# A change to a kernel

A Trainium2 kernel in Tile. Each change is traced through the code before it is run; then its result is given, and at the end why.

## The inputs

From the reference program:

~~~python
D_MODEL = 1024
BATCH = 1
SEQ = 512
DEPTH = 2
CTX_LEN = 256
GRID_W = 64
EPS = 1e-6
F32 = jnp.float32
ATT_HEADS = 8
ATT_KV_HEADS = 2
ATT_GROUP = ATT_HEADS // ATT_KV_HEADS
HEAD_DIM = 64
WINDOW = 128
WBLK = 128
ROPE_BASE = 10000.0
ROPE_AXIS_DIM = HEAD_DIM // 2
ROPE_FREQS = ROPE_AXIS_DIM // 2
GLA_HEADS = 4
GLA_DK = 64
GLA_DV = 128
GLA_RANK = 16
GLA_TAU = 16.0
RET_HEADS = 4
RET_DK = 64
RET_DV = 128
CHUNK = 64
N_BRANCH = 3
BRANCH_W = ATT_HEADS * HEAD_DIM
D_FF = 2816
CONV_W = 3
IN_SIZES = (
    ATT_HEADS * HEAD_DIM, ATT_KV_HEADS * HEAD_DIM, ATT_KV_HEADS * HEAD_DIM,
    GLA_HEADS * GLA_DK, GLA_HEADS * GLA_DK, GLA_HEADS * GLA_DV, GLA_HEADS * GLA_DV,
    2 * GLA_RANK,
    RET_HEADS * RET_DK, RET_HEADS * RET_DK, RET_HEADS * RET_DV, RET_HEADS * RET_DV,
    N_BRANCH * D_MODEL,
)
D_IN = sum(IN_SIZES)
kernel_name = 'hybrid_parallel_mixer_dit'
_drawn_inputs = setup_inputs
def setup_inputs(seed: int = 0) -> dict:
    key = jax.random.key(seed)
    ks = jax.random.split(key, 24)
    D = D_MODEL
    def nrm(k, shape, scale):
        return jax.random.normal(k, shape, F32) * scale
    ret_base = jnp.log(-jnp.log(1.0 - 2.0 ** (-5.0 - jnp.arange(RET_HEADS, dtype=F32))))
    return {
        'x': nrm(ks[0], (BATCH, SEQ, D), 1.0),
        'c': nrm(ks[1], (BATCH, D), 1.0),
        'ctx': nrm(ks[2], (BATCH, CTX_LEN, D), 1.0),
        'c_ctx': nrm(ks[3], (D,), 1.0),
        'ada_w': nrm(ks[4], (DEPTH, D, 6 * D), 0.5 * D ** -0.5),
        'ada_b': nrm(ks[5], (DEPTH, 6 * D), 0.02),
        'norm1_g': 1.0 + nrm(ks[6], (DEPTH, D), 0.05),
        'norm2_g': 1.0 + nrm(ks[7], (DEPTH, D), 0.05),
        'w_in': nrm(ks[8], (DEPTH, D, D_IN), D ** -0.5),
        'attn_q_norm_g': 1.0 + nrm(ks[9], (DEPTH, HEAD_DIM), 0.05),
        'attn_k_norm_g': 1.0 + nrm(ks[10], (DEPTH, HEAD_DIM), 0.05),
        'attn_sink': nrm(ks[11], (DEPTH, ATT_HEADS), 0.5),
        'gla_gate_w': nrm(ks[12], (DEPTH, 2, GLA_RANK, GLA_HEADS * GLA_DK), GLA_RANK ** -0.5),
        'gla_gate_b': nrm(ks[13], (DEPTH, 2, GLA_HEADS * GLA_DK), 0.1),
        'gla_out_norm_g': 1.0 + nrm(ks[14], (DEPTH, GLA_DV), 0.05),
        'ret_log_decay': ret_base[None, None, :] + nrm(ks[15], (DEPTH, 2, RET_HEADS), 0.1),
        'ret_out_norm_g': 1.0 + nrm(ks[16], (DEPTH, RET_DV), 0.05),
        'w_branch': nrm(ks[17], (DEPTH, N_BRANCH, BRANCH_W, D), BRANCH_W ** -0.5),
        'w_out': nrm(ks[18], (DEPTH, D, D), D ** -0.5),
        'ffn_up': nrm(ks[19], (DEPTH, D, 2 * D_FF), D ** -0.5),
        'ffn_conv_w': nrm(ks[20], (DEPTH, CONV_W, 2 * D_FF), CONV_W ** -0.5),
        'ffn_conv_b': nrm(ks[21], (DEPTH, 2 * D_FF), 0.02),
        'ffn_down': nrm(ks[22], (DEPTH, D_FF, D), D_FF ** -0.5),
    }
def setup_inputs(seed=0):
    import zlib
    import numpy as np
    out = dict(_drawn_inputs(seed))
    spreads = {}
    factors = {'attn_q_norm_g': 8.0,
     'attn_k_norm_g': 8.0,
     'attn_sink': 8.0,
     'gla_gate_b': 7.836,
     'gla_out_norm_g': 7.313,
     'ret_out_norm_g': 7.05,
     'ffn_conv_b': 6.754,
     'norm2_g': 2.982}
    for name, (base, spread) in spreads.items():
        noise = np.random.default_rng([zlib.crc32(name.encode()), seed]).standard_normal(out[name].shape)
        drawn = base * np.exp(spread * noise) if base else spread * noise
        out[name] = jnp.asarray(drawn.astype(out[name].dtype))
    for name, factor in factors.items():
        out[name] = (out[name] * factor).astype(out[name].dtype)
    return out
~~~

## The kernel

This version passes the check below. Parts that the changes do not touch are left out, as marked.

~~~python
# ... lines 1 to 4 stand in the diff
from concourse import mybir
F32 = mybir.dt.float32
F32R = mybir.dt.float32r
AF = mybir.ActivationFunctionType
ALU = mybir.AluOpType
AX = mybir.AxisListType
PSUM = bass.MemoryType.PSUM
DRAM = bass.MemoryType.DRAM
L, D, KD = 2, 1024, 8
TL, TC = 512, 256
TA = TL + TC
# ... lines 16 to 18 left out
BIG = 3.0e38
NEG = -1.0e30
# ... lines 21 to 29 stand in the diff
SML = {}
_n = 0
for _name, _w in [("cc", 16), ("adab", 96), ("n1g", 16), ("n2g", 16), ("qg", 2), ("kg", 2),
                  ("sink", 16), ("gng", 2), ("rng", 2), ("reta", 16), ("retb", 8), ("retc", 8),
# ... lines 34 to 37 left out
def constants():
# ... lines 39 to 54 left out
    cos, sin = np.cos(ang).astype(f), np.sin(ang).astype(f)
# ... lines 56 to 68 left out
    con = np.concatenate([np.asarray(c[k], f) for k in CON], 1)
    ret = np.concatenate([np.maximum(i - j, 0), np.maximum(j - i, 0),
                          np.broadcast_to(i + 1, (128, 128)), np.broadcast_to(128 - i, (128, 128))], 1)
    return np.ascontiguousarray(con, f), np.ascontiguousarray(ret, f)
def pack(a):
    A = {k: np.asarray(v) for k, v in a.items()}
# ... lines 75 to 77 left out
    def units(w):
        K, N = w.shape
        return w.reshape(K // 128, 128, N // 128, 128).transpose(2, 1, 0, 3)
    def rows(v, n=128):
        return np.broadcast_to(v, (n,) + v.shape).reshape(n, -1)
    r = {}
    r["x0"] = kp(np.concatenate([A["x"][0].T, A["ctx"][0].T], 1))
    con, ret = constants()
# ... lines 86 to 97 left out
    s["reta"] = rows(rd)
    pr = rd.reshape(2, 2, 2, 2)
    s["retb"] = np.concatenate([rows(pr[..., 0], 64), rows(pr[..., 1], 64)], 0)
    s["retc"] = np.concatenate([rows(rd[:, 0], 64), rows(rd[:, 1], 64)], 0)
# ... lines 102 to 108 stand in the diff
    r["win"] = np.stack([units(main[l]) for l in range(L)])
    r["wga"] = np.stack([kp(wi[l, :, g0:g0 + 32]) for l in range(L)])
    gw = np.zeros((2, 33, 512), f)
    gw[:, 0:16, 0:256] = A["gla_gate_w"][:, 0]
# ... lines 113 to 117 left out
    r["wbr"] = np.stack([np.stack([units(wb[l, z]) for z in range(3)]) for l in range(L)])
    r["wo"] = np.stack([units(A["w_out"][l]) for l in range(L)])
    r["up"] = np.stack([units(A["ffn_up"][l]) for l in range(L)])
    r["dn"] = np.stack([units(A["ffn_down"][l]) for l in range(L)])
# ... lines 122 to 128 stand in the diff
def shape(k):
    return SHAPES[k]
U_AQ, U_AK, U_AV, U_GQ, U_GK, U_GV, U_GR = 0, 4, 5, 6, 8, 10, 14
U_RQ, U_RK, U_RV, U_RG, U_MG = 18, 20, 22, 26, 30
SWAP = [(i + 16) % 32 for i in range(32)]
FNEXT = {4: 5, 5: 0, 0: 1, 1: 2, 2: 3}
# ... lines 135 to 140 stand in the diff
        self.dbg = dbg or {}
        P = lambda **k: ctx.enter_context(tc.tile_pool(**k))
        self.cp = P(name="cp", bufs=1)
# ... lines 144 to 156 stand in the diff
        return self.sp.tile(list(shape), dt, name=name or f"slot{k}", tag=f"s{k}")
    def pg(self):
        return self.pp.tile([128, 1024], F32, name="pg", tag="pg", bufs=2)
    def psS(self):
        return self.pp.tile([128, 1024], F32, name="ps", tag="ps", bufs=1)
    def pm(self):
        return self.pp.tile([128, 512], F32, name="pm", tag="pm", bufs=2)
    def c(self, name, a=0, b=None):
        lo, hi = CON[name]
        return self.con[:, lo + a: (hi if b is None else lo + b)]
    def s(self, name, a, b=None):
        lo, _ = SML[name]
        return self.sml[:, lo + a: lo + (a + 1 if b is None else b)]
# ... lines 170 to 172 left out
    def weights(self, src, nk, m=128):
        nc = self.nc
        raw = self.wp.tile([128, 8, 128], F32, name="raw", tag="raw", bufs=2)
        hi = self.wp.tile([128, 8, 128], F32R, name="whi", tag="whi", bufs=2)
        lo = self.wp.tile([128, 8, 128], F32R, name="wlo", tag="wlo", bufs=2)
# ... lines 178 to 183 left out
    def product(self, ps, w, nk, h, cols, m=128):
# ... lines 185 to 190 left out
    def split(self, src, hi, lo, eng=None):
        nc = self.nc
        nc.scalar.activation(out=hi, in_=src, func=AF.Copy)
        (eng or nc.vector).tensor_tensor(out=lo, in0=src, in1=hi.bitcast(F32), op=ALU.subtract)
    def setup(self):
        nc, i = self.nc, self.i
# ... lines 197 to 203 stand in the diff
        self.cs = self.cp.tile([128, 8, 32], F32, name="cs")
        nc.vector.memset(self.cs, 0.0)
        nc.scalar.activation(out=self.cs[:, :, 0:2], in_=self.s("cc", 0, 16).rearrange("p (k v) -> p k v", v=2),
                             func=AF.Silu)
        self.mod = [self.cp.tile([128, 48, 2], F32, name=f"mod{l}") for l in range(L)]
        self.nsink = self.cp.tile([128, 16], F32, name="nsink")
        nc.vector.tensor_scalar(out=self.nsink, in0=self.s("sink", 0, 16), scalar1=-1.0, scalar2=None, op0=ALU.mult)
        self.lg = self.cp.tile([128, 32], F32, name="lgam")
# ... lines 212 to 232 stand in the diff
        ps = self.psS()
        for k in range(8):
            sq = self.t3("sq")
            nc.scalar.activation(out=sq[:, 0:ncol], in_=x(k), func=AF.Square)
            g = k % 4
            for lo, hi in segs:
                nc.tensor.matmul(ps[32 * g:32 * g + 32, lo:hi], self.c("ones32"), sq[:, lo:hi],
                                 start=(k < 4), stop=(k >= 4))
        part = self.t3("part")
# ... lines 242 to 245 left out
        ssq = self.smp.tile([128, 8], F32, name="ssq", tag="nsm")
        for t in range(nt):
            p = pt if t < 4 else pt2
            nc.tensor.transpose(p[:, (t % 4) * 128:(t % 4) * 128 + 128], part[:, t * 128:t * 128 + 128], self.c("ident"))
        for t0, p in ((0, pt), (4, pt2)):
            n = min(nt - t0, 4)
            if n > 0:
                nc.vector.tensor_reduce(
                    out=ssq[:, t0:t0 + n],
                    in_=p[:, 0:n * 128].rearrange("p (t g r) -> p t g r", g=4, r=32)[:, :, :, 0],
                    axis=AX.X, op=ALU.add)
        rs = self.smp.tile([128, 8], F32, name="rs", tag="nsm")
        nc.scalar.activation(out=rs[:, 0:nt], in_=ssq[:, 0:nt], func=AF.Sqrt, scale=1.0 / D, bias=self.epsD[:, 0:1])
        nc.vector.reciprocal(out=rs[:, 0:nt], in_=rs[:, 0:nt])
# ... lines 260 to 282 stand in the diff
        ps = self.pg()
        self.product(ps, w, 8, h, cols)
        return ps
    def rope(self, dst, src, eng=None):
        nc = self.nc
        sw = self.t2("sw")
        nc.vector.stream_shuffle(out=sw, in_=src, mask=SWAP)
        t = self.t2("rt")
# ... lines 291 to 304 stand in the diff
        qc = A if nq > 512 else A[:1]
        QS = [self.slot(k, [128, 4, TA], F32R, name=f"QS{k}") for k in range(2)]
        KK = self.slot(2, [128, 2, 2, TA], F32R, name="KK")
        Va = self.cp.tile([128, 6, 128], F32, name="Va", tag="Va", bufs=1)
        ssp = self.psS()
        qsb = []
        for n, u in enumerate([U_AK] + list(range(U_AQ, U_AQ + 4))):
            isk = u == U_AK
# ... lines 313 to 319 stand in the diff
                                    scalar2=None, op0=ALU.mult)
            if isk:
                rk = self.head_rs(l, [sq], hi, 64.0 * EPS, 1.0)
                kb = self.psS()
# ... lines 324 to 338 left out
            else:
                n = u - U_AQ
                self.rope(raw[:, 0:TL], raw[:, 0:TL])
                for par in range(2):
                    a, b = 64 * par, 64 * (1 - par)
                    hd = 2 * n + par
                    q = QS[hd // 4][:, hd % 4]
                    nc.scalar.activation(out=q[a:a + 64, 0:hi], in_=raw[a:a + 64, 0:hi], func=AF.Copy)
# ... lines 347 to 358 stand in the diff
        ps = self.psS()
        for u, sq in enumerate(sqs):
            for lo in range(0, ncol, 512):
                hi = min(lo + 512, ncol)
                nc.tensor.matmul(ps[32 * u:32 * u + 32, lo:hi], self.c("hsel"), sq[:, lo:hi], start=True, stop=True)
        part = self.t3("part")
# ... lines 365 to 367 left out
        for t0 in range(0, nt, 4):
# ... lines 369 to 371 left out
            for t in range(t0, t0 + m):
                nc.tensor.transpose(p[:, (t - t0) * w:(t - t0) * w + w], part[0:w, t * 128:t * 128 + 128],
                                    self.c("ident")[0:w, 0:w])
            nc.scalar.activation(
                out=rs[:, t0:t0 + m, 0:nu, :],
                in_=p[:, 0:m * w].rearrange("p (t u r) -> p t u r", u=nu, r=32)[:, :, :, 0:2],
# ... lines 378 to 387 stand in the diff
        for t in range(nt):
            lat = t < 4
# ... lines 390 to 393 left out
            W = nb * 128 + 256
            blocks = list(range(k0, k1)) + [4, 5]
            ts = slice(t * 128, t * 128 + 128)
# ... lines 397 to 403 stand in the diff
                    ps = self.psS()
                    for a in range(2):
                        if nb:
                            nc.tensor.matmul(ps[:, c0:512], q, KK[:, a, kv, k0 * 128:k1 * 128], start=(a == 0), stop=(a == 1))
                        nc.tensor.matmul(ps[:, 512:768], q, KK[:, a, kv, 512:768], start=(a == 0), stop=(a == 1))
                    S = ps[:, c0:768]
# ... lines 410 to 412 left out
                    else:
                        if t == 3:
                            nc.vector.tensor_tensor(out=ps[:, c0:c0 + 128], in0=ps[:, c0:c0 + 128], in1=self.c("band", 0, 128), op=ALU.add)
                            nc.vector.tensor_reduce(out=m0, in_=S, axis=AX.X, op=ALU.max)
                        else:
                            mk = self.c("band", 0, 640) if t > 0 else self.c("band", 128, 640)
                            nc.vector.tensor_tensor_reduce(out=S, in0=S, in1=mk, op0=ALU.add, op1=ALU.max,
# ... lines 420 to 429 stand in the diff
                nc.scalar.activation(out=st[:, 3, :], in_=st[:, 3, :], func=AF.Exp)
                nc.vector.tensor_tensor(out=st[:, 2, :], in0=st[:, 2, :], in1=st[:, 3, :], op=ALU.add)
                nc.vector.reciprocal(out=st[:, 4, :], in_=st[:, 2, :])
# ... lines 433 to 439 stand in the diff
                        nc.tensor.transpose(pt[:, n * 128:n * 128 + 128], pr[n][:, b * 128:b * 128 + 128], self.c("ident"))
                    T = self.t2("PT")
                    if b % 2:
                        nc.vector.tensor_copy(out=T, in_=pt)
                    else:
                        nc.scalar.activation(out=T, in_=pt, func=AF.Copy)
# ... lines 446 to 455 stand in the diff
        qc = A if nq > 512 else A[:1]
        nqc = qc[-1][1]
        gqk = self.slot(4, [128, 2, 2, TA], name="gqk")
        gv = self.slot(3, [128, 6, 512], name="gv")
        ga = self.cp.tile([33, TA], F32, name="ga", tag="ga", bufs=1)
        w = self.weights(self.i["wga"][l], 8, m=32)
        ps = self.pg()
        self.product(ps, w, 8, h, A, m=32)
        nc.vector.memset(ga[32:33, :], 1.0)
        nc.scalar.activation(out=ga[0:32, :], in_=ps[0:32, 0:TA], func=AF.Copy)
        gw = self.cp.tile([33, 512], F32, name="gw", tag="gd", bufs=1)
        nc.sync.dma_start(out=gw, in_=self.i["gw"][l])
# ... lines 468 to 484 stand in the diff
        og = self.dp.tile([6, 128, 512], F32, name=f"og{l}")
        ssq = self.smp.tile([128, 6, 4], F32, name="gss", tag="oss", bufs=1)
        nc.vector.memset(S[0:64, 4], 0.0)
        nc.vector.memset(S[64:128, 5], 0.0)
        for t in FORDER:
            ts = slice(t * 128, t * 128 + 128)
# ... lines 491 to 498 left out
            nc.tensor.matmul(p[:, 0:256], self.c("tsf"), lg[:, t, 0:256], start=True, stop=True)
            nc.tensor.matmul(p[:, 256:512], self.c("tsb"), lg[:, t, 256:512], start=True, stop=True)
# ... lines 501 to 504 left out
                nc.tensor.transpose(pk[:, pa * 128:pa * 128 + 128], gqk[:, 1, pa, ts], self.c("ident"))
# ... lines 506 to 510 left out
            ke = self.t2("ke")
            nc.vector.tensor_tensor(
                out=ke.rearrange("p (h d c) -> p h d c", h=4, d=2),
                in0=e.rearrange("p (d h c) -> p h d c", h=4, d=2),
# ... lines 515 to 521 stand in the diff
                nc.vector.scalar_tensor_tensor(out=d, in0=S[64:128, t, hd, :], scalar=E[64:128, t, hd, 1:2], in1=d,
                                               op0=ALU.mult, op1=ALU.add)
        order = FORDER if nq > 512 else FORDER[2:]
        for t in order:
            ts = slice(t * 128, t * 128 + 128)
# ... lines 527 to 530 left out
                    nc.tensor.matmul(p[:, o:o + 128], lg[:, t, o:o + 128], self.c("tcb" if d else "tcf"), start=True, stop=True)
# ... lines 532 to 535 left out
            for src, ee, dst, eng in ((0, ec, qs, nc.vector), (1, en, ks, nc.gpsimd)):
                for d in range(2):
                    for par in range(2):
                        r = slice(64 * par, 64 * par + 64)
                        eng.tensor_tensor(
                            out=dst[64 * d:64 * d + 64].rearrange("p (pa par t) -> p par pa t", pa=2, par=2)[:, par],
# ... lines 542 to 547 stand in the diff
                    r = slice(64 * d, 64 * d + 64)
                    nc.tensor.matmul(ps[:, 512 * d + 128 * hd:512 * d + 128 * hd + 128],
                                     ks[r, 128 * hd:128 * hd + 128], qs[r, 128 * hd:128 * hd + 128], start=True, stop=True)
            at, ab = self.t2("at"), self.t2("ab")
            for d, dst in ((0, at), (1, ab)):
                nc.vector.scalar_tensor_tensor(
                    out=dst.rearrange("p (h t) -> p h t", h=4),
                    in0=ps[:, 512 * d:512 * d + 512].rearrange("p (h t) -> p h t", h=4), scalar=BIG,
                    in1=self.c("mkb" if d else "mkf").unsqueeze(1).to_broadcast([128, 4, 128]),
                    op0=ALU.min, op1=ALU.mult)
            nc.gpsimd.tensor_tensor(out=at, in0=at, in1=ab, op=ALU.add)
# ... lines 559 to 566 stand in the diff
        for hd in range(4):
            nc.tensor.matmul(p[:, 128 * hd:128 * hd + 128], ke[:, 128 * hd:128 * hd + 128],
# ... lines 569 to 575 left out
    def out_tile(self, t, at, qs, sc, v, og, ssq):
        nc = self.nc
        p = self.pm()
        for hd in range(4):
# ... lines 580 to 585 left out
        sq = self.t2("osq")
        nc.scalar.activation(out=sq, in_=p, func=AF.Square)
        nc.vector.tensor_reduce(out=ssq[:, t, :], in_=sq.rearrange("p (h v) -> p h v", h=4), axis=AX.X, op=ALU.add)
    def ret_cols(self, l, h, nq):
        nc = self.nc
        A = [(0, 512), (512, 768)]
        qc = A if nq > 512 else A[:1]
        nqc = qc[-1][1]
        rqk = self.slot(0, [128, 2, 2, TA], name="rqk")
        rv = self.slot(1, [128, 6, 512], name="rv")
        for n in range(4):
# ... lines 597 to 603 stand in the diff
                ps = self.unit(l, u0 + p, h, cols)
# ... lines 605 to 611 stand in the diff
        nc.sync.dma_start(out=rc[:, 0:512], in_=self.i["rcon"])
        ga = lambda d, hd: self.lg[:, 8 * l + 4 * d + hd:8 * l + 4 * d + hd + 1]
        Dt = self.cp.tile([128, 4, 128], F32, name="Dt", tag="gd", bufs=1)
# ... lines 615 to 618 left out
        for d, dst in ((0, Dt), (1, tmp.rearrange("p (h t) -> p h t", h=4))):
            for hd in range(4):
                nc.scalar.activation(out=dst[:, hd, :], in_=rc[:, 128 * d:128 * d + 128], func=AF.Exp, scale=ga(d, hd))
            nc.vector.tensor_tensor(out=dst, in0=dst, in1=self.c("mkb" if d else "mkf").unsqueeze(1).to_broadcast([128, 4, 128]), op=ALU.mult)
        nc.vector.tensor_tensor(out=Dt, in0=Dt, in1=tmp.rearrange("p (h t) -> p h t", h=4), op=ALU.add)
        for d in range(2):
            for pa in range(2):
                j = 16 + 4 * l + 2 * d + pa
                nc.scalar.activation(out=qt[:, d, pa, :], in_=rc[:, 256 + 128 * d:384 + 128 * d], func=AF.Exp,
                                     scale=self.lg[:, j:j + 1])
        nc.vector.tensor_tensor(out=kt.rearrange("p h d -> p d h"), in0=self.c("pos").rearrange("p (d h) -> p d h", d=2),
                                in1=self.lg[:, 8 * l:8 * l + 8].rearrange("p (d h) -> p d h", d=2), op=ALU.mult)
# ... lines 631 to 638 stand in the diff
        ssq = self.smp.tile([128, 6, 4], F32, name="rss", tag="rss", bufs=1)
        nc.vector.memset(S[0:64, 4], 0.0)
        nc.vector.memset(S[64:128, 5], 0.0)
        for t in FORDER:
            ts = slice(t * 128, t * 128 + 128)
            pk = self.pm()
            for pa in range(2):
                nc.tensor.transpose(pk[:, pa * 128:pa * 128 + 128], rqk[:, 1, pa, ts], self.c("ident"))
            ke = self.t2("ke")
            nc.vector.tensor_tensor(
                out=ke.rearrange("p (h d c) -> p h d c", h=4, d=2),
# ... lines 650 to 656 stand in the diff
                nc.vector.scalar_tensor_tensor(out=d, in0=S[64:128, t, hd, :], scalar=sd[64:128, hd:hd + 1], in1=d,
                                               op0=ALU.mult, op1=ALU.add)
        order = FORDER if nq > 512 else FORDER[2:]
        for t in order:
            ts = slice(t * 128, t * 128 + 128)
# ... lines 662 to 669 left out
            for hd in range(4):
                r = slice(64 * (hd % 2), 64 * (hd % 2) + 64)
                o = 512 * (hd % 2) + 128 * (hd // 2)
                nc.tensor.matmul(p[:, o:o + 128], rqk[r, 1, hd // 2, ts], rqk[r, 0, hd // 2, ts], start=True, stop=True)
            at = self.t2("at")
            hv = lambda v: v.rearrange("p (pa par t) -> p par pa t", pa=2, par=2)
# ... lines 676 to 696 stand in the diff
        rs = self.smp.tile([128, 6, 4], F32, name="ors", tag="ors", bufs=1)
        nc.scalar.activation(out=rs[:, 0:nt], in_=ssq[:, 0:nt], func=AF.Sqrt, scale=1.0 / 128, bias=self.epsD[:, 0:1])
        nc.vector.reciprocal(out=rs[:, 0:nt], in_=rs[:, 0:nt])
        for t in range(nt):
            ts = slice(t * 128, t * 128 + 128)
            o = self.t2("ol")
            nc.sync.dma_start(out=o, in_=og[t])
            ov = o.rearrange("p (h v) -> p h v", h=4)
            nc.vector.tensor_tensor(out=ov, in0=ov, in1=rs[:, t].unsqueeze(2).to_broadcast([128, 4, 128]), op=ALU.mult)
            p = self.pm()
            for hd in range(4):
                nc.tensor.transpose(p[:, 128 * hd:128 * hd + 128], ov[:, hd, :], self.c("ident"))
            y = self.t2("y")
            for hd in range(4):
# ... lines 711 to 717 stand in the diff
        for d in range(8):
            ps = self.unit(l, U_MG + 8 * z + d, h, cols)
            sg = self.t3("sg")
            nc.scalar.activation(out=sg[:, 0:n], in_=ps[:, 0:n], func=AF.Tanh, scale=0.5)
            w = self.weights(self.i["wbr"][l, z, d], 4)
            ps = self.pg()
            self.product(ps, w, 4, y, cols)
            m = M[d // 4][:, d % 4, 0:n]
            if z == 0:
                nc.vector.scalar_tensor_tensor(out=m, in0=sg[:, 0:n], scalar=1.0, in1=ps[:, 0:n], op0=ALU.add, op1=ALU.mult)
# ... lines 728 to 733 stand in the diff
            nc.vector.scalar_tensor_tensor(out=X(d)[:, lo:hi], in0=ps[:, lo:hi], scalar=gate(d, v), in1=xin[:, lo:hi],
                                           op0=ALU.mult, op1=ALU.add)
    def layer(self, l, x, xd):
        nc = self.nc
        A = [(0, 512), (512, 768)]
        last = l == L - 1
# ... lines 740 to 770 stand in the diff
            self.split(M[k // 4][:, k % 4, 0:nq], mh[:, k, 0:nq], ml[:, k, 0:nq])
        mod = self.mod[l]
        g1 = self.smp.tile([128, 8, 2], F32, name="g1", tag="g1")
        nc.vector.tensor_scalar(out=g1, in0=mod[:, 16:24, :], scalar1=0.5, scalar2=None, op0=ALU.mult)
        Xs = [self.slot(k, [128, 4, TA], name=f"X{k}") for k in (1, 3)]
        X = lambda k: Xs[k // 4][:, k % 4, :]
        for d in range(8):
            w = self.weights(self.i["wo"][l, d], 8)
            ps = self.pg()
            self.product(ps, w, 8, lambda k, part: (mh if part == 0 else ml)[:, k, :], cols)
            xin = self.t3("xin")
# ... lines 782 to 787 stand in the diff
            al = [self.slot(k, [128, 4, TA], F32R, name=f"al{k}") for k in (4, 5)]
            for t in range(t0, t1):
                ab = []
                for half in range(2):
# ... lines 792 to 795 left out
                    acc = self.t3("acc")
                    cw = lambda j: self.s("cw", 132 * l + 3 * u + j)
                    nc.scalar.activation(out=acc[:, 0:nq], in_=ps[:, 0:nq], func=AF.Identity, scale=cw(1),
                                         bias=self.s("cb", 44 * l + u))
                    for lo, hi in cols:
                        nc.vector.scalar_tensor_tensor(out=acc[:, lo + 1:hi], in0=ps[:, lo:hi - 1], scalar=cw(0),
                                                       in1=acc[:, lo + 1:hi], op0=ALU.mult, op1=ALU.add)
                        nc.vector.scalar_tensor_tensor(out=acc[:, lo:hi - 1], in0=ps[:, lo + 1:hi], scalar=cw(2),
                                                       in1=acc[:, lo:hi - 1], op0=ALU.mult, op1=ALU.add)
                    ab.append(acc)
# ... lines 806 to 811 stand in the diff
                w = self.weights(self.i["dn"][l, d, :, t0 * 128:t1 * 128], ng)
                ps = self.pg()
                self.product(ps, w, ng, lambda k, part: (ah if part == 0 else al)[k // 4][:, k % 4, :], cols)
# ... lines 815 to 824 left out
    def run(self):
        nc = self.nc
        self.setup()
        x0 = self.i["x0"].rearrange("p (k t) -> p k t", k=8)
# ... lines 829 to 835 stand in the diff
def build(nc):
# ... lines 837 to 848 left out
~~~

## The check

Each version is built for the chip and then run in the instruction-level simulator with its race detector on. The run must end, and the outputs must be finite and agree with the reference within bounds. A version can fail by a data race, a semaphore race, a deadlock, NaN or inf, wrong values, a read of memory that it has not written, or a refusal by the build. The simulator fills memory that was never written with NaN and refuses most reads of bytes that still belong to an earlier tile. Tile gives a tile its slot at its first write; tiles of one tag take their slots in the order in which the code first writes them, while other ready work may be reordered; a deadlock over slots is found when the kernel is built.

## Change 1, to the kernel above

~~~diff
--- before.py
+++ after.py
@@ -1,4 +1,5 @@
 from contextlib import ExitStack
+from itertools import chain
 import numpy as np
 import concourse.bass as bass
 import concourse.tile as tile
@@ -21,9 +22,9 @@
 GROUPS = [(0, 8), (8, 15), (15, 22)]
 CON = {}
 _n = 0
-for _name, _w in [("ident", 128), ("tcf", 128), ("tcb", 128), ("tsf", 128), ("tsb", 128),
-                  ("mkf", 128), ("mkb", 128), ("band", 640), ("cos", 512), ("sin", 512),
-                  ("hsf", 2), ("hsb", 2), ("pos", 8), ("ones32", 32), ("hsel", 32), ("sel2", 2)]:
+for _name, _w in [("ident", 128), ("ones32", 32), ("hsel", 32), ("sel2", 2), ("hsf", 2), ("hsb", 2), ("pos", 8),
+                  ("cos", 512), ("sin", 512), ("band", 640), ("tcf", 128), ("tcb", 128), ("tsf", 128),
+                  ("tsb", 128), ("mkf", 128), ("mkb", 128)]:
     CON[_name] = (_n, _n + _w)
     _n += _w
 NCON = _n
@@ -102,7 +103,10 @@
     s["cw"] = A["ffn_conv_w"].reshape(2, 3, 44, 128).transpose(3, 0, 2, 1).reshape(128, 264)
     s["cb"] = A["ffn_conv_b"].reshape(2, 44, 128).transpose(2, 0, 1).reshape(128, 88)
     r["sml"] = np.concatenate([s[k] for k in SML], 1)
-    r["ada"] = np.stack([units(A["ada_w"][l]) for l in range(L)])
+    r["ada"] = units(A["ada_w"][0][:, :2048])
+    adt = A["ada_w"].transpose(0, 2, 1).reshape(2, 48, 128, 2, 512)
+    r["adv"] = adt.transpose(0, 3, 1, 2, 4)
+    r["crow"] = rows(np.stack([A["c"][0], A["c_ctx"]]).reshape(2, 2, 512).transpose(1, 0, 2))
     wi = A["w_in"]
     g0 = 512 + 128 + 128 + 256 + 256 + 512 + 512
     main = np.concatenate([wi[:, :, :g0], wi[:, :, g0 + 32:]], 2)
@@ -122,7 +126,7 @@
     return {k: np.ascontiguousarray(v.reshape(shape(k))) for k, v in r.items()}
 SHAPES = {
     "x0": (128, KD * TA), "con": (128, NCON), "rcon": (128, 512), "sml": (128, NSML),
-    "ada": (L, 48, 128, 1024), "win": (L, 54, 128, 1024), "wga": (L, 128, 256), "gw": (L, 33, 512),
+    "ada": (16, 128, 1024), "adv": (L, 2, 48, 128, 512), "crow": (128, 2048), "win": (L, 54, 128, 1024), "wga": (L, 128, 256), "gw": (L, 33, 512),
     "wbr": (L, 3, 8, 128, 512), "wo": (L, 8, 128, 1024), "up": (L, 44, 128, 1024),
     "dn": (L, 8, 128, NFF * 128),
 }
@@ -135,6 +139,25 @@
 BNEXT = {5: 4, 4: 3, 3: 2, 2: 1, 1: 0}
 FORDER = [4, 5, 0, 1, 2, 3]
 BORDER = [5, 4, 3, 2, 1, 0]
+def mingle(a, b, n, drain=True):
+    for c in a:
+        yield c
+        for _ in range(n):
+            c = next(b, None)
+            if c is None:
+                break
+            yield c
+    if drain:
+        yield from b
+def weave(main, side=iter(()), rate=0.0, drain=True):
+    due = 0.0
+    for c in main:
+        due += rate * c
+        while due >= 1.0:
+            next(side, None)
+            due -= 1.0
+    for _ in side if drain else ():
+        pass
 class Prog:
     def __init__(self, tc, ctx, ins, out, dbg=None):
         self.tc, self.nc, self.i, self.out = tc, tc.nc, ins, out
@@ -144,13 +167,15 @@
         self.hp = P(name="hp", bufs=1)
         self.wp = P(name="wp", bufs=2)
         self.sp = P(name="sp", bufs=1)
-        self.t3p = P(name="t3p", bufs=8)
+        self.t3p = P(name="t3p", bufs=4)
         self.t2p = P(name="t2p", bufs=6)
         self.smp = P(name="smp", bufs=2)
         self.pp = P(name="pp", bufs=2, space=PSUM)
         self.dp = P(name="dp", bufs=1, space=DRAM)
     def t3(self, name, n=TA, dt=F32):
         return self.t3p.tile([128, n], dt, name=name, tag="t3")
+    def tP(self, name):
+        return self.t3p.tile([128, TA], F32, name=name, tag="P")
     def t2(self, name, shape=(128, 512), dt=F32):
         return self.t2p.tile(list(shape), dt, name=name, tag="t2")
     def slot(self, k, shape, dt=F32, name=None):
@@ -197,7 +222,9 @@
         self.con = self.cp.tile([128, NCON], F32, name="con")
         self.sml = self.cp.tile([128, NSML], F32, name="sml")
         nc.scalar.dma_start(out=self.sml, in_=i["sml"])
-        nc.scalar.dma_start(out=self.con, in_=i["con"])
+        n1 = CON["cos"][0]
+        nc.scalar.dma_start(out=self.con[:, 0:n1], in_=i["con"][:, 0:n1])
+        self.con_rest = lambda: nc.scalar.dma_start(out=self.con[:, n1:], in_=i["con"][:, n1:])
         self.epsD = self.cp.tile([128, 2], F32, name="eps")
         nc.vector.memset(self.epsD[:, 0:1], EPS)
         nc.vector.memset(self.epsD[:, 1:2], 64.0 * EPS)
@@ -212,21 +239,47 @@
         a, b = SML["reta"][0], SML["retc"][1]
         nc.scalar.activation(out=self.lg, in_=self.sml[:, a:b], func=AF.Exp)
         nc.vector.tensor_scalar(out=self.lg, in0=self.lg, scalar1=-1.0, scalar2=None, op0=ALU.mult)
-    def ada(self, l, tiles):
-        nc = self.nc
-        for t in tiles:
-            raw = self.wp.tile([128, 8, 128], F32, name="ra", tag="raw", bufs=2)
-            nc.sync.dma_start(out=raw.rearrange("p a b -> p (a b)"), in_=self.i["ada"][l, t])
-            ps = self.pm()
+    def ada(self, l, tiles, raws=None):
+        nc = self.nc
+        for n, t in enumerate(tiles):
+            if raws and n < len(raws):
+                raw = raws[n]
+            else:
+                raw = self.wp.tile([128, 8, 128], F32, name="ra", tag="raw", bufs=2)
+                nc.sync.dma_start(out=raw.rearrange("p a b -> p (a b)"), in_=self.i["ada"][t])
+            ps = self.pg()
             for k in range(8):
                 g = k % 4
                 nc.tensor.matmul(ps[32 * g:32 * g + 32, 0:128], self.cs[:, k, :], raw[:, k, :],
                                  start=(k < 4), stop=(k >= 4))
             sb = self.smp.tile([128, 128], F32, name="adsb", tag="adsb", bufs=1)
             nc.vector.tensor_copy(out=sb, in_=ps[:, 0:128])
-            nc.tensor.matmul(ps[:, 256:258], sb, self.c("sel2"), start=True, stop=True)
-            nc.vector.tensor_scalar(out=self.mod[l][:, t, :], in0=ps[:, 256:258],
+            nc.tensor.matmul(ps[:, 512:514], sb, self.c("sel2"), start=True, stop=True)
+            nc.vector.tensor_scalar(out=self.mod[l][:, t, :], in0=ps[:, 512:514],
                                     scalar1=self.s("adab", 48 * l + t), scalar2=None, op0=ALU.add)
+            yield 1.0
+    def ada_rows(self, l, jobs):
+        nc = self.nc
+        junk = self.t2("junk")
+        for hf in range(2):
+            cr = []
+            for v in range(2):
+                t = self.t2("crow")
+                nc.sync.dma_start(out=t, in_=self.i["crow"][:, 1024 * hf + 512 * v:1024 * hf + 512 * v + 512])
+                nc.scalar.activation(out=t, in_=t, func=AF.Silu)
+                cr.append(t)
+            for t, nv in jobs:
+                raw = self.t2("adr")
+                nc.sync.dma_start(out=raw, in_=self.i["adv"][l, hf, t])
+                for v in range(nv):
+                    m = self.mod[l][:, t, v:v + 1]
+                    acc = self.smp.tile([128, 1], F32, name="aacc", tag="aacc") if hf else m
+                    nc.vector.scalar_tensor_tensor(out=junk, in0=raw, scalar=1.0, in1=cr[v], op0=ALU.mult, op1=ALU.mult,
+                                                   accum_out=acc)
+                    if hf:
+                        nc.vector.scalar_tensor_tensor(out=m, in0=m, scalar=self.s("adab", 48 * l + t), in1=acc,
+                                                       op0=ALU.add, op1=ALU.add)
+                yield 1.0
     def norm(self, x, gname, l, sh0, sc0, ncol):
         nc = self.nc
         segs = [(0, 512)] + ([(512, ncol)] if ncol > 512 else [])
@@ -260,23 +313,21 @@
         pb = self.psS()
         for t in range(nt):
             nc.tensor.transpose(pb[:, t * 128:t * 128 + 128], rs[:, t:t + 1].to_broadcast([128, 128]), self.c("ident"))
-        rb = self.t3("rb")
-        nc.scalar.activation(out=rb[:, 0:ncol], in_=pb[:, 0:ncol], func=AF.Copy)
         A = self.smp.tile([128, 8, 2], F32, name="A", tag="A")
         nv = len(segs)
-        nc.vector.scalar_tensor_tensor(
-            out=A, in0=self.mod[l][:, sc0:sc0 + 8, :], scalar=1.0,
-            in1=self.s(gname, 8 * l, 8 * l + 8).unsqueeze(2).to_broadcast([128, 8, 2]),
-            op0=ALU.add, op1=ALU.mult)
         hh = self.hp.tile([128, 8, TA], F32R, name="hh", tag="hh")
         hl = self.hp.tile([128, 8, TA], F32R, name="hl", tag="hl")
         for k in range(8):
             h = self.t3("h")
-            nc.vector.tensor_tensor(out=h[:, 0:ncol], in0=x(k), in1=rb[:, 0:ncol], op=ALU.mult)
+            nc.vector.tensor_scalar(out=A[:, k, :], in0=self.mod[l][:, sc0 + k, :], scalar1=1.0,
+                                    scalar2=self.s(gname, 8 * l + k), op0=ALU.add, op1=ALU.mult)
             for v, (lo, hi) in enumerate(segs):
-                nc.vector.tensor_scalar(out=h[:, lo:hi], in0=h[:, lo:hi], scalar1=A[:, k, v:v + 1],
-                                        scalar2=self.mod[l][:, sh0 + k, v:v + 1], op0=ALU.mult, op1=ALU.add)
-            self.split(h[:, 0:ncol], hh[:, k, 0:ncol], hl[:, k, 0:ncol])
+                nc.vector.scalar_tensor_tensor(out=h[:, lo:hi], in0=x(k)[:, lo:hi], scalar=A[:, k, v:v + 1],
+                                               in1=pb[:, lo:hi], op0=ALU.mult, op1=ALU.mult)
+                sh = self.mod[l][:, sh0 + k, v:v + 1]
+                nc.scalar.activation(out=hh[:, k, lo:hi], in_=h[:, lo:hi], func=AF.Identity, bias=sh)
+                nc.vector.scalar_tensor_tensor(out=hl[:, k, lo:hi], in0=h[:, lo:hi], scalar=sh,
+                                               in1=hh[:, k, lo:hi].bitcast(F32), op0=ALU.add, op1=ALU.subtract)
         return lambda k, part: (hh if part == 0 else hl)[:, k, :]
     def unit(self, l, u, h, cols):
         w = self.weights(self.i["win"][l, u], 8)
@@ -291,14 +342,12 @@
         nc.vector.tensor_tensor(out=t, in0=src, in1=self.c("cos"), op=ALU.mult)
         nc.gpsimd.tensor_tensor(out=sw, in0=sw, in1=self.c("sin"), op=ALU.mult)
         nc.vector.tensor_tensor(out=dst, in0=t, in1=sw, op=ALU.add)
-    def to_tokens(self, dst, src, tiles):
-        nc = self.nc
-        for g in range(0, len(tiles), 4):
-            ts = tiles[g:g + 4]
-            p = self.pm()
-            for n, t in enumerate(ts):
-                nc.tensor.transpose(p[:, n * 128:n * 128 + 128], src[:, t * 128:t * 128 + 128], self.c("ident"))
-            nc.scalar.activation(out=dst(ts), in_=p[:, 0:len(ts) * 128].rearrange("p (t c) -> p t c", c=128), func=AF.Copy)
+    def to_tokens(self, dst, src):
+        nc = self.nc
+        p = self.pg()
+        for t in range(6):
+            nc.tensor.transpose(p[:, t * 128:t * 128 + 128], src[:, t * 128:t * 128 + 128], self.c("ident"))
+        nc.scalar.activation(out=dst, in_=p[:, 0:TA].rearrange("p (t c) -> p t c", c=128), func=AF.Copy)
     def att_cols(self, l, h, nq):
         nc = self.nc
         A = [(0, 512), (512, 768)]
@@ -313,7 +362,7 @@
             cols = A if isk else qc
             hi = cols[-1][1]
             ps = self.unit(l, u, h, cols)
-            sq = self.t3("sq")
+            sq = self.tP("sq")
             nc.scalar.activation(out=sq[:, 0:hi], in_=ps[:, 0:hi], func=AF.Square)
             raw = self.t3("qraw")
             nc.vector.tensor_scalar(out=raw[:, 0:hi], in0=ps[:, 0:hi], scalar1=self.s("kg" if isk else "qg", l),
@@ -347,12 +396,14 @@
                     nc.vector.tensor_tensor(out=q[b:b + 64, 0:hi], in0=raw[a:a + 64, 0:hi],
                                             in1=q[a:a + 64, 0:hi].bitcast(F32), op=ALU.subtract)
                 qsb.append(sq)
+            yield 7.0
         rq = self.head_rs(l, qsb, qc[-1][1], EPS, 1.0 / 64)
         ps = self.unit(l, U_AV, h, A)
         v = self.t3("v")
         nc.scalar.activation(out=v, in_=ps[:, 0:TA], func=AF.Copy)
-        self.to_tokens(lambda ts: Va[:, ts[0]:ts[-1] + 1, :], v, list(range(6)))
-        return QS, KK, Va, rq
+        self.to_tokens(Va, v)
+        self.att = QS, KK, Va, rq
+        yield 7.0
     def head_rs(self, l, sqs, ncol, eps, scale):
         nc = self.nc
         nt, nu = ncol // 128, len(sqs)
@@ -378,10 +429,11 @@
                 func=AF.Sqrt, scale=scale, bias=b)
         nc.vector.reciprocal(out=rs[:, 0:nt, 0:nu, :], in_=rs[:, 0:nt, 0:nu, :])
         return rs
-    def att_mix(self, l, QS, KK, Va, rq, nq):
-        nc = self.nc
+    def att_mix(self, l, nq):
+        nc = self.nc
+        QS, KK, Va, rq = self.att
         nt = nq // 128
-        oa = self.dp.tile([128, 4, TA], F32, name=f"oa{l}")
+        oa = self.oa = self.dp.tile([128, 4, TA], F32, name=f"oa{l}")
         nrq = self.smp.tile([128, 6, 8], F32, name="nrq", tag="nrq", bufs=1)
         nc.vector.tensor_scalar(out=nrq[:, 0:nt], in0=rq.rearrange("p t u r -> p t (u r)")[:, 0:nt], scalar1=-1.0, scalar2=None, op0=ALU.mult)
         rqv = rq.rearrange("p t u r -> p t (u r)")
@@ -397,7 +449,11 @@
             for sg in range(2):
                 heads = [2 * sg, 2 * sg + 1, 4 + 2 * sg, 5 + 2 * sg]
                 st = self.smp.tile([128, 5, 4], F32, name="st", tag="st")
-                pr = []
+                if sg:
+                    pr = [self.tP("P") for _ in range(4)]
+                else:
+                    p4 = self.slot(5, [128, 4, TA], name="P4")
+                    pr = [p4[:, n, :] for n in range(4)]
                 for n, hd in enumerate(heads):
                     kv = hd // 4
                     q = QS[kv][:, hd % 4, ts]
@@ -420,10 +476,9 @@
                                                            scale=1.0, scalar=-BIG, accum_out=m0)
                     nc.vector.tensor_scalar(out=st[:, 1, n:n + 1], in0=m0, scalar1=nrq[:, t, hd:hd + 1],
                                             scalar2=self.nsink[:, 8 * l + hd:8 * l + hd + 1], op0=ALU.mult, op1=ALU.min)
-                    p = self.t3("P")
-                    nc.scalar.activation(out=p[:, 0:W], in_=S, func=AF.Exp, scale=rqv[:, t, hd:hd + 1],
+                    nc.scalar.activation(out=pr[n][:, 0:W], in_=S, func=AF.Exp, scale=rqv[:, t, hd:hd + 1],
                                          bias=st[:, 1, n:n + 1], accum_out=st[:, 2, n:n + 1])
-                    pr.append(p)
+                    yield
                 for g in range(2):
                     nc.vector.tensor_tensor(out=st[:, 3, 2 * g:2 * g + 2], in0=st[:, 1, 2 * g:2 * g + 2],
                                             in1=self.s("sink", 8 * l + heads[2 * g], 8 * l + heads[2 * g] + 2), op=ALU.add)
@@ -433,7 +488,8 @@
                 for n in range(4):
                     nc.vector.tensor_scalar(out=pr[n][:, 0:W], in0=pr[n][:, 0:W], scalar1=st[:, 4, n:n + 1],
                                             scalar2=None, op0=ALU.mult)
-                po = self.psS()
+                po = self.pm()
+                yield
                 for b, kb in enumerate(blocks):
                     pt = self.pm()
                     for n in range(4):
@@ -446,10 +502,10 @@
                     for kv in range(2):
                         nc.tensor.matmul(po[64 * kv:64 * kv + 64, 0:256], Va[:, kb, 64 * kv:64 * kv + 64],
                                          T[:, 256 * kv:256 * kv + 256], start=(b == 0), stop=(b == len(blocks) - 1))
+                    yield
                 o = self.smp.tile([128, 256], F32, name="osb", tag="osb", bufs=1)
                 nc.scalar.activation(out=o, in_=po[:, 0:256], func=AF.Copy)
                 nc.sync.dma_start(out=oa[:, 2 * sg:2 * sg + 2, ts], in_=o.rearrange("p (g q) -> p g q", q=128))
-        return oa
     def gla_cols(self, l, h, nq):
         nc = self.nc
         A = [(0, 512), (512, 768)]
@@ -468,17 +524,21 @@
         for p in range(2):
             ps = self.unit(l, U_GK + p, h, A)
             nc.scalar.activation(out=gqk[:, 1, p, :], in_=ps[:, 0:TA], func=AF.Copy)
+            yield 7.0
         for n in range(4):
             ps = self.unit(l, U_GV + n, h, A)
             v = self.t3("v")
             nc.scalar.activation(out=v, in_=ps[:, 0:TA], func=AF.Copy)
-            self.to_tokens(lambda ts: gv[:, ts[0]:ts[-1] + 1, n * 128:n * 128 + 128], v, list(range(6)))
+            self.to_tokens(gv[:, :, n * 128:n * 128 + 128], v)
+            yield 7.0
         for p in range(2):
             ps = self.unit(l, U_GQ + p, h, qc)
             nc.scalar.activation(out=gqk[:, 0, p, 0:nqc], in_=ps[:, 0:nqc], func=AF.Copy, scale=0.125)
-        return gqk, gv, ga, gw
-    def gla_mix(self, l, gqk, gv, ga, gw, nq):
-        nc = self.nc
+            yield 7.0
+        self.gla = gqk, gv, ga, gw
+    def gla_mix(self, l, nq):
+        nc = self.nc
+        gqk, gv, ga, gw = self.gla
         lg = self.slot(5, [128, 6, 512], name="lg")
         S = self.slot(2, [128, 6, 4, 128], name="Sg")
         E = self.smp.tile([128, 6, 4, 2], F32, name="E", tag="E", bufs=1)
@@ -515,7 +575,9 @@
                 in1=pk[:, 0:256].rearrange("p (h c) -> p h c", h=4).unsqueeze(2).to_broadcast([128, 4, 2, 64]),
                 op=ALU.mult)
             nc.scalar.activation(out=E[:, t], in_=pk[:, 256:264].rearrange("p (h e) -> p h e", h=4), func=AF.Exp)
+            yield
             self.states(S, t, ke, gv, lambda hd: E[0:64, t, hd, 1:2])
+            yield
         for t in BORDER[1:-1]:
             for hd in range(4):
                 d = S[64:128, BNEXT[t], hd, :]
@@ -542,6 +604,7 @@
                             in0=gqk[r, src, :, ts],
                             in1=ee[r].rearrange("p (d pa t) -> p d pa t", d=2, pa=2)[:, d],
                             op=ALU.mult)
+            yield
             ps = self.psS()
             for d in range(2):
                 for hd in range(4):
@@ -559,8 +622,10 @@
             sc = self.t2("sc")
             nc.gpsimd.tensor_tensor(out=sc.rearrange("p (h v) -> p h v", h=4), in0=S[:, t],
                                     in1=E[:, t, :, 0:1].to_broadcast([128, 4, 128]), op=ALU.mult)
+            yield
             self.out_tile(t, at, qs, sc, gv, og, ssq)
-        return og, ssq
+            yield
+        self.gout = og, ssq
     def states(self, S, t, ke, v, dec):
         nc = self.nc
         p = self.pm()
@@ -597,7 +662,8 @@
             ps = self.unit(l, U_RV + n, h, A)
             v = self.t3("v")
             nc.scalar.activation(out=v, in_=ps[:, 0:TA], func=AF.Copy)
-            self.to_tokens(lambda ts: rv[:, ts[0]:ts[-1] + 1, n * 128:n * 128 + 128], v, list(range(6)))
+            self.to_tokens(rv[:, :, n * 128:n * 128 + 128], v)
+            yield 7.0
         for which, u0, cols, sc in ((1, U_RK, A, 0.125), (0, U_RQ, qc, 1.0)):
             for p in range(2):
                 n = cols[-1][1]
@@ -605,7 +671,8 @@
                 dst = rqk[:, which, p, :]
                 nc.scalar.activation(out=dst[:, 0:n], in_=ps[:, 0:n], func=AF.Copy, scale=sc)
                 self.rope(dst[:, 0:TL], dst[:, 0:TL])
-        return rqk, rv
+                yield 7.0
+        self.ret = rqk, rv
     def ret_tables(self, l):
         nc = self.nc
         rc = self.t3("rc")
@@ -631,8 +698,9 @@
         nc.scalar.activation(out=kt, in_=kt, func=AF.Exp)
         nc.scalar.activation(out=sd, in_=self.lg[:, 24 + 4 * l:28 + 4 * l], func=AF.Exp, scale=128.0)
         return Dt, qt, kt, sd
-    def ret_mix(self, l, rqk, rv, tab, nq):
-        nc = self.nc
+    def ret_mix(self, l, tab, nq):
+        nc = self.nc
+        rqk, rv = self.ret
         Dt, qt, kt, sd = tab
         S = self.slot(3, [128, 6, 4, 128], name="Sr")
         orr = self.dp.tile([6, 128, 512], F32, name=f"or{l}")
@@ -650,7 +718,9 @@
                 in0=kt.unsqueeze(3).to_broadcast([128, 4, 2, 64]),
                 in1=pk[:, 0:256].rearrange("p (h c) -> p h c", h=4).unsqueeze(2).to_broadcast([128, 4, 2, 64]),
                 op=ALU.mult)
+            yield
             self.states(S, t, ke, rv, lambda hd: sd[0:64, hd:hd + 1])
+            yield
         for t in BORDER[1:-1]:
             for hd in range(4):
                 d = S[64:128, BNEXT[t], hd, :]
@@ -676,21 +746,25 @@
             nc.vector.tensor_tensor(
                 out=hv(at), in0=p.rearrange("p (par pa t) -> p par pa t", par=2, pa=4)[:, :, 0:2],
                 in1=hv(Dt.rearrange("p h t -> p (h t)")), op=ALU.mult)
+            yield
             self.out_tile(t, at, qs, S[:, t].rearrange("p h v -> p (h v)"), rv, orr, ssq)
-        return orr, ssq
+            yield
+        self.rout = orr, ssq
     def gates(self, l, u0, gname, h, cols):
         nc = self.nc
         n = cols[-1][1]
-        G = []
+        G = self.G = []
         for hd in range(4):
             ps = self.unit(l, u0 + hd, h, cols)
-            g = self.t3("G")
+            g = self.tP("G")
             nc.scalar.activation(out=g[:, 0:n], in_=ps[:, 0:n], func=AF.Silu)
             nc.vector.tensor_scalar(out=g[:, 0:n], in0=g[:, 0:n], scalar1=self.s(gname, l), scalar2=None, op0=ALU.mult)
             G.append(g)
-        return G
-    def finish(self, l, og, ssq, G, nq, slots):
-        nc = self.nc
+            yield n / 98.0
+    def finish(self, l, out, nq, slots):
+        nc = self.nc
+        og, ssq = out
+        G = self.G
         nt = nq // 128
         yh = self.slot(slots[0], [128, 4, TA], F32R, name="yh")
         yl = self.slot(slots[1], [128, 4, TA], F32R, name="yl")
@@ -711,7 +785,8 @@
                 nc.vector.tensor_tensor(out=y[:, 128 * hd:128 * hd + 128], in0=p[:, 128 * hd:128 * hd + 128],
                                         in1=G[hd][:, ts], op=ALU.mult)
             self.split(y.rearrange("p (h t) -> p h t", h=4), yh[:, :, ts], yl[:, :, ts])
-        return lambda k, part: (yh if part == 0 else yl)[:, k, :]
+            yield
+        self.y = lambda k, part: (yh if part == 0 else yl)[:, k, :]
     def branch(self, l, z, h, y, M, cols):
         nc = self.nc
         n = cols[-1][1]
@@ -728,6 +803,7 @@
             else:
                 nc.vector.scalar_tensor_tensor(out=sg[:, 0:n], in0=sg[:, 0:n], scalar=1.0, in1=ps[:, 0:n], op0=ALU.add, op1=ALU.mult)
                 nc.gpsimd.tensor_tensor(out=m, in0=m, in1=sg[:, 0:n], op=ALU.add)
+            yield n / 65.0
     def residual(self, X, d, xin, ps, gate, segs):
         nc = self.nc
         for v, (lo, hi) in enumerate(segs):
@@ -740,31 +816,26 @@
         nq = TL if last else TA
         cols = A[:1] if last else A
         h = self.norm(x, "n1g", l, 0, 8, TA)
-        QS, KK, Va, rq = self.att_cols(l, h, nq)
-        oa = self.att_mix(l, QS, KK, Va, rq, nq)
-        gqk, gv, ga, gw = self.gla_cols(l, h, nq)
-        og, gss = self.gla_mix(l, gqk, gv, ga, gw, nq)
+        big = l == 0
+        weave(self.att_cols(l, h, nq))
+        weave(self.gla_cols(l, h, nq), self.att_mix(l, nq), 1.6 if big else 1.2)
+        weave(self.ret_cols(l, h, nq), self.gla_mix(l, nq), 0.55 if big else 0.5)
         tab = self.ret_tables(l)
-        rqk, rv = self.ret_cols(l, h, nq)
-        orr, rss = self.ret_mix(l, rqk, rv, tab, nq)
-        G = self.gates(l, U_GR, "gng", h, cols)
-        if l == 0:
-            self.ada(0, range(16, 48))
+        weave(self.gates(l, U_GR, "gng", h, cols), self.ret_mix(l, tab, nq), 0.9)
         M = [self.slot(k, [128, 4, TA], name=f"M{k}") for k in (2, 4)]
         oh = self.slot(5, [128, 4, TA], F32R, name="oh")
         ol = self.slot(0, [128, 4, TA], F32R, name="ol")
         for k in range(4):
             o = self.t3("oin")
-            nc.sync.dma_start(out=o[:, 0:nq], in_=oa[:, k, 0:nq])
+            nc.sync.dma_start(out=o[:, 0:nq], in_=self.oa[:, k, 0:nq])
             self.split(o[:, 0:nq], oh[:, k, 0:nq], ol[:, k, 0:nq])
-        self.branch(l, 0, h, lambda k, part: (oh if part == 0 else ol)[:, k, :], M, cols)
-        y = self.finish(l, og, gss, G, nq, (1, 3))
-        G = self.gates(l, U_RG, "rng", h, cols)
-        self.branch(l, 1, h, y, M, cols)
-        y = self.finish(l, orr, rss, G, nq, (0, 5))
-        self.branch(l, 2, h, y, M, cols)
-        if l == 0:
-            self.ada(1, range(48))
+        weave(self.branch(l, 0, h, lambda k, part: (oh if part == 0 else ol)[:, k, :], M, cols),
+              self.finish(l, self.gout, nq, (1, 3)), 0.1)
+        fill = self.ada_rows(0, [(t, 2) for t in range(16, 48)]) if big else iter(())
+        y = self.y
+        weave(self.gates(l, U_RG, "rng", h, cols))
+        weave(mingle(self.branch(l, 1, h, y, M, cols), fill, 4, False), self.finish(l, self.rout, nq, (0, 5)), 0.1)
+        weave(mingle(self.branch(l, 2, h, self.y, M, cols), fill, 4))
         mh = self.hp.tile([128, 8, TA], F32R, name="mh", tag="hh")
         ml = self.hp.tile([128, 8, TA], F32R, name="ml", tag="hl")
         for k in range(8):
@@ -782,6 +853,7 @@
             nc.sync.dma_start(out=xin[:, 0:nq], in_=xd[:, d, 0:nq])
             self.residual(X, d, xin, ps, lambda d, v: g1[:, d, v:v + 1], cols)
         h2 = self.norm(lambda k: X(k)[:, 0:nq], "n2g", l, 24, 32, nq)
+        fill = self.ada_rows(1, [(t, 2 if t < 16 else 1) for t in range(48)]) if l == 0 else iter(())
         for g, (t0, t1) in enumerate(GROUPS):
             ng = t1 - t0
             ah = [self.slot(k, [128, 4, TA], F32R, name=f"ah{k}") for k in (0, 2)]
@@ -806,6 +878,8 @@
                 a, b = ab
                 nc.scalar.activation(out=a[:, 0:nq], in_=a[:, 0:nq], func=AF.Silu)
                 nc.vector.tensor_tensor(out=a[:, 0:nq], in0=a[:, 0:nq], in1=b[:, 0:nq], op=ALU.mult)
+                for _ in range(5):
+                    next(fill, None)
                 k = t - t0
                 self.split(a[:, 0:nq], ah[k // 4][:, k % 4, 0:nq], al[k // 4][:, k % 4, 0:nq])
             for d in range(8):
@@ -829,7 +903,15 @@
         Xs = [self.slot(k, [128, 4, TA], name=f"X{k}") for k in (1, 3)]
         for s in range(2):
             nc.sync.dma_start(out=Xs[s], in_=x0[:, 4 * s:4 * s + 4, :])
-        self.ada(0, [t for k in range(8) for t in (8 + k, k)])
+        first = [t for k in range(8) for t in (8 + k, k)]
+        raws = []
+        for n, k in enumerate((0, 2, 4, 5)):
+            big = self.slot(k, [128, 3, 8, 128], name="aw")
+            for j in range(3):
+                nc.sync.dma_start(out=big[:, j].rearrange("p k c -> p (k c)"), in_=self.i["ada"][first[3 * n + j]])
+                raws.append(big[:, j])
+        self.con_rest()
+        weave(self.ada(0, first, raws))
         x, xd = (lambda k: Xs[k // 4][:, k % 4, :]), x0
         for l in range(L):
             x, xd = self.layer(l, x, xd)
~~~

### Trace

1. The diff, in order.
   - `chain` is imported. `CON` is reordered with the same names and widths.
   - `ada` shrinks to 16 units. `adv` and `crow` are new inputs.
   - `mingle` and `weave` interleave generators.
   - `t3p` goes from 8 buffers of tag `t3` to 4 of `t3` and 4 of `P`.
   - The `con` DMA is cut in two.
   - `ada` takes preloaded tiles and moves from `pm` to `pg`. `ada_rows` computes modulation on VectorE with tag `t2` and a new small tag `aacc`.
   - `norm` reads `pb` in PSUM directly. `to_tokens` uses `pg`.
   - `att_mix` puts P in slot 5 or tag `P`, and `po` in `pm`.
   - gla, ret, gates and finish become generators that pass results through `self`; branch becomes a generator too.
   - `layer` weaves them. The FFN loop advances `ada_rows(1, ...)`. `run` loads 12 ada units into slots 0, 2, 4 and 5.

2. Constants. The first part ends at `CON["cos"][0]` = 128+32+32+2+2+2+8 = 206, and the second DMA takes the rest, so `con` is wholly written. The startup users `ident`, `sel2` and `ones32` lie in the first part. All lookups go by name. Closed.

3. Startup. `[128, 3, 8, 128]` is 3072 floats, equal to the slot's 4*768. `first` has 16 entries; `3 * n + j` covers 0 to 11, and the last four take tag `raw`. Index `t` runs to 15, inside `ada` (16, ...). The result goes to `ps[:, 512:514]`, the second bank of `pg`, while the sums sit in the first. Slots 1 and 3 hold X. Closed.

4. `ada_rows` data. `crow` is laid out as (half, v, 512), read at `1024 * hf + 512 * v`. `adv` is (l, half, t, column, k), read as `[l, hf, t]`. Half 0 accumulates into `m`; half 1 into `acc`, then `m = (m + adab) + acc`. Both halves of K=1024 are covered. The Trainium skill does not say which operation this accumulator uses; a sum is what the code needs.

5. Can `t2` (6 buffers) block on a suspended generator? At a yield `ada_rows` holds `junk` and two `crow`: 3. `finish` holds none at its yield and takes `o` and `y` when running: 5. `adr` is finished before each yield. At its yields `gla_mix` holds `ke`, or `qs` and `ks`, or `at`, `qs` and `sc`: at most 3, and `rope` in `ret_cols` adds `sw` and `t`, making 5. The printed sets fit.

6. PSUM. `pg` has 2*2 banks, `ps` 2 and `pm` 2: 8 in all. In `att_mix`, `pt` of block 0 is written first, then `po`. Block 1's `pt` takes the slot that block 0's releases after the copy to `T`, while `po` keeps the other. Does the woven `gla_cols` take `pm` or `psS`? It uses `unit` and `to_tokens`, both on `pg`. Every `psS` score tile is read by the Exp before its yield. No cycle there.

7. Tag `P`, 4 buffers. `att_cols` writes the K square, then four Q squares. The K square is consumed by `head_rs(l, [sq], ...)` before the fourth Q square needs its buffer. The Q squares end with `rq`. With `sg` = 1, four P tiles; each is released by its transposes. G then takes four, read by `finish`, and the next gates run after that weave has drained. Closed.

8. Slots under interleaving. Attention holds 0, 1 and 2, with P4 in 5; gla columns write 4 and 3. Then `ret_cols` writes 0 and 1 beside gla's 2, 3, 4 and 5. `ret_mix` takes 3 after gla has drained. M is 2 and 4, `oh`/`ol` 5 and 0, the first y 1 and 3, the second y 0 and 5 after branch 0 has drained. `y = self.y` is saved before the second `finish` replaces it. Closed.

9. `norm`. `pb` stays in the single `psS` through the k loop, and nothing in that loop asks for another. Each VectorE instruction there has one tensor from PSUM. The skill's PSUM page allows at most one, so this is legal. The result (x*A*rb)+shift is the old formula reordered.

10. Who writes `self.mod` before its reads? Layer 0: tiles 0 to 15 by `ada`, both columns. Tiles 16 to 47 come from `[(t, 2) for t in range(16, 48)]`, 64 steps: 32 beside branch 1, the rest drained by the final `mingle`. This precedes `g1` and `norm2`. Complete.

11. Layer 1: `[(t, 2 if t < 16 else 1) for t in range(48)]`. That is 96 steps, and the FFN offers 22*5 = 110, so the generator finishes. For t = 0..15 both v are written. For t = 16: `for v in range(nv)` with nv = 1 writes only `self.mod[1][:, 16, 0:1]`. The same holds up to t = 47. Column 1 of tiles 16 to 47 is written by nothing in this generator.

12. Is that column read? In layer 1 the code runs `nc.vector.tensor_scalar(out=g1, in0=mod[:, 16:24, :], scalar1=0.5, ...)`, which covers both v with no condition on `last`. So it reads `mod[1][:, 16:24, 1]`. Then `norm(..., 24, 32, nq)` executes `in0=self.mod[l][:, sc0 + k, :]` with sc0 = 32 and reads tiles 32 to 39 at v = 1 as well.

13. Does something else fill it? `setup` allocates `self.mod` with `self.cp.tile([128, 48, 2], F32, name=f"mod{l}")` in a `bufs=1` pool under its own name. The printed `setup` memsets `cs` and the eps tile, not `mod`. The old `self.ada(1, range(48))`, which wrote both columns of every tile through `ps[:, 256:258]`, is removed. The bytes are never written.

14. Does the value reach the output? With `last`, `cols = A[:1]`, so `residual` uses only v = 0, and `norm` has one segment. The value stays in `g1[..., 1]` and `A[:, k, 1]` and never enters an output. The instruction still reads never-written memory, and the check names that read as a failure in itself.

15. Weighing. Interleaving, slots, PSUM and layouts close on the printed lines. The certain fault on every schedule is the layer 1 `g1` instruction reading `mod[1][:, 16:24, 1]`, followed by the `norm2` scale read. Its cause is a read of bytes with no writer. The forecast is a failure by a read of unwritten memory, at `g1` in layer 1.

Verdict before the run: it reads memory that it has not written, or goes out of bounds (chance of passing: 14 in 100).

### Result

The version read memory that it had not written, or went out of bounds.

~~~text
RuntimeError: Attempt to read data for sbuf tensor mod1_92 (id: 11) accessed memory that's partially uninitialized
~~~

## Trying a fix

Steps 11 to 13 found it: `mod1_92` is `self.mod[1]`, partially uninitialized because column 1 of tiles 16 to 47 has no writer. Here the job list is to supply both columns; narrowing the `g1` and `norm` reads would leave any reader in the left-out lines uncovered.

~~~diff
--- before.py
+++ after.py
@@ -854,5 +854,5 @@
             self.residual(X, d, xin, ps, lambda d, v: g1[:, d, v:v + 1], cols)
         h2 = self.norm(lambda k: X(k)[:, 0:nq], "n2g", l, 24, 32, nq)
-        fill = self.ada_rows(1, [(t, 2 if t < 16 else 1) for t in range(48)]) if l == 0 else iter(())
+        fill = self.ada_rows(1, [(t, 2) for t in range(48)]) if l == 0 else iter(())
         for g, (t0, t1) in enumerate(GROUPS):
             ng = t1 - t0
~~~

Each of the 48 tiles gets both columns in each half. The yields stay at 96 against 110 advances, so the generator still finishes within the layer 0 FFN. No tile or slot is added; 64 more reductions and 32 more final sums reuse `junk`, `crow` and `aacc`, as the layer 0 jobs do. The remaining risk is a fault in the woven layer 1 code or wrong values, hidden so far by the early stop. Chance of passing: 84 in 100.

The patched version passed the check.

The run confirms that two-column jobs clear the read and that the values hold; nothing was run on a chip. The patch cures the fault, giving up the saving on column 1 of tiles 16 to 47. "No tile or slot is added" is half false: no slot is, but 32 more `aacc` tiles are drawn. The worry about left-out readers is a guess. Narrowing the `g1` and `norm` reads would keep the saving.

## Why change 1 failed

The deciding rule, that a VectorE read of SBUF bytes never written fails even when its result goes unused, rests on the stated check and the printed result. The removed `self.ada(1, range(48))` had written both columns of every tile, which protected the full-width reads in the passing kernel.

By the code a chip would compute stale values in layer 1's `g1[:, :, 1]` and its second norm's `A[:, k, 1]`, which are never used. So only the checker objects (not run).

The trace in hindsight. The forecast of the failure was right, and by the real cause. Steps 11 to 13 decided it.

Step 9 is false in "Each VectorE instruction there has one tensor from PSUM": of the three kinds in that loop only the one with `in1=pb[:, lo:hi]` reads PSUM, and the other two read none, so the legality finding stands.

Step 12's second read, in the second norm, is a real second place of the same fault; the patched version covers it by writing the bytes. Step 4 assumed that the accumulator sums. The patched version keeps the body of `ada_rows` and passes, which supports that reading, and the slot and PSUM closings of steps 5 to 8 with it.

To carry over. When a change stops computing columns of a persistent tile that the last layer does not need, check every later read of that tile for full-width slices such as `mod[:, 16:24, :]`, including those whose extra results are never used.
